# A change to a kernel

A Trainium2 kernel in raw Bass. Each change is traced through the code before it is run; then its result is given, and at the end why.

## The inputs

From the reference program:

~~~python
D_MODEL = 1024
BATCH = 1
SEQ = 1024
DEPTH = 1
DEC_BATCH = 1
DEC_SEQ = 512
PAST_LEN = 128
HEAD_DIM = 64
DA_HEADS = 4
DA_QK = DA_HEADS * 2 * HEAD_DIM
DA_V = DA_HEADS * 2 * HEAD_DIM
WA_Q_HEADS = 8
WA_KV_HEADS = 2
WA_REP = WA_Q_HEADS // WA_KV_HEADS
WA_Q = WA_Q_HEADS * HEAD_DIM
WA_KV = WA_KV_HEADS * HEAD_DIM
WINDOW = 128
BLOCK = 128
C_DA_Q = 0
C_DA_K = C_DA_Q + DA_QK
C_DA_V = C_DA_K + DA_QK
C_WA_Q = C_DA_V + DA_V
C_WA_K = C_WA_Q + WA_Q
C_WA_V = C_WA_K + WA_KV
IN_COLS = C_WA_V + WA_KV
MIX_WIDTH = DA_V + WA_Q
N_BUCKETS = 32
MAX_DISTANCE = 128
N_BIAS_HEADS = DA_HEADS + WA_Q_HEADS
N_EXPERTS = 16
EXPERT_FF = 1024
CAPACITY_FACTOR = 2
RMS_EPS = 1e-6
SUBLN_EPS = 1e-5
kernel_name = "hybrid_diffattn_swa_ec_encoder"
_drawn_inputs = setup_inputs
def setup_inputs(seed: int = 0) -> dict:
    key = jax.random.key(seed)
    ks = jax.random.split(key, 20)
    f32 = jnp.float32
    nrm = lambda k, shape, s: jax.random.normal(k, shape, f32) * s
    return {
        "x_prompt": nrm(ks[0], (BATCH, SEQ, D_MODEL), 1.0),
        "x_sample": nrm(ks[1], (DEC_BATCH, DEC_SEQ, D_MODEL), 1.0),
        "rel_bias": nrm(ks[2], (N_BUCKETS, N_BIAS_HEADS), 0.1),
        "norm1": 1.0 + nrm(ks[3], (DEPTH, D_MODEL), 0.01),
        "w_in": nrm(ks[4], (DEPTH, D_MODEL, IN_COLS), D_MODEL ** -0.5),
        "lam_q1": nrm(ks[5], (DEPTH, HEAD_DIM), 0.1),
        "lam_k1": nrm(ks[6], (DEPTH, HEAD_DIM), 0.1),
        "lam_q2": nrm(ks[7], (DEPTH, HEAD_DIM), 0.1),
        "lam_k2": nrm(ks[8], (DEPTH, HEAD_DIM), 0.1),
        "subln_g": 1.0 + nrm(ks[9], (DEPTH, 2 * HEAD_DIM), 0.01),
        "sink": nrm(ks[10], (DEPTH, WA_Q_HEADS), 0.5),
        "w_o": nrm(ks[11], (DEPTH, MIX_WIDTH, D_MODEL), MIX_WIDTH ** -0.5),
        "norm2": 1.0 + nrm(ks[12], (DEPTH, D_MODEL), 0.01),
        "w_router": nrm(ks[13], (DEPTH, D_MODEL, N_EXPERTS), D_MODEL ** -0.5),
        "w_gate": nrm(ks[14], (DEPTH, N_EXPERTS, D_MODEL, EXPERT_FF), D_MODEL ** -0.5),
        "w_up": nrm(ks[15], (DEPTH, N_EXPERTS, D_MODEL, EXPERT_FF), D_MODEL ** -0.5),
        "w_down": nrm(ks[16], (DEPTH, N_EXPERTS, EXPERT_FF, D_MODEL), EXPERT_FF ** -0.5),
        "final_norm": 1.0 + nrm(ks[17], (D_MODEL,), 0.01),
    }
def setup_inputs(seed=0):
    import zlib
    import numpy as np
    out = dict(_drawn_inputs(seed))
    spreads = {}
    factors = {'norm1': 4.081,
     'lam_q1': 27.413,
     'subln_g': 6.257,
     'sink': 8.0,
     'norm2': 5.886,
     'final_norm': 32.939}
    for name, (base, spread) in spreads.items():
        noise = np.random.default_rng([zlib.crc32(name.encode()), seed]).standard_normal(out[name].shape)
        drawn = base * np.exp(spread * noise) if base else spread * noise
        out[name] = __import__('jax').numpy.asarray(drawn.astype(out[name].dtype))
    for name, factor in factors.items():
        out[name] = (out[name] * factor).astype(out[name].dtype)
    return out
~~~

## The kernel

This version passes the check below. Parts that the changes do not touch are left out, as marked.

~~~python
from contextlib import ExitStack
import math
import numpy as np
import concourse.bass as bass
from concourse import mybir
F32 = mybir.dt.float32
F32R = mybir.dt.float32r
U32 = mybir.dt.uint32
ALU = mybir.AluOpType
ACT = mybir.ActivationFunctionType
AX = mybir.AxisListType
P = 128
D = 1024
KT = D // P
N_PROMPT, N_SAMPLE = 1024, 512
N = N_PROMPT + N_SAMPLE
TILES = N // P
CHUNK = 512
CHUNKS = N // CHUNK
TPC = CHUNK // P
HD = 64
DA_HEADS = 4
WA_PAIRS = 4
IN_COLS = 2304
C_DA_V, C_WA_Q, C_WA_K = 1024, 1536, 2048
SLAB = 256
WINDOW = 128
BUCKETS, MAX_DIST, BIAS_HEADS = 32, 128, 12
DA_ROW = 2 * N_PROMPT
WA_ROW = 4 * P
BIAS_COLS = DA_ROW + WA_ROW
MASKED = -1.0e30
EXPERTS, FF = 16, 1024
CAP_P, CAP_S = 2 * N_PROMPT // EXPERTS, 2 * N_SAMPLE // EXPERTS
SLOTS = CAP_P + CAP_S
HALF_ROW, SAMPLE_ROW = 32, 64
LIST_ROWS = SAMPLE_ROW + EXPERTS
# ... lines 38 to 41 left out
ROUNDS, PROMPT_ROUNDS = TILES // 2, N_PROMPT // P // 2
RMS_EPS, SUBLN_EPS = 1e-6, 1e-5
LAMBDA_INIT = 0.8 - 0.6 * math.exp(-0.3 * 0)
# ... lines 45 to 52 left out
        return stack.enter_context(self.nc.semaphore(name))
def bank(p, b, cols=512, start=0):
    return p.psum[:, b * 512 + start:b * 512 + start + cols]
def transposed_tile(p, b):
    return p.psum[:, b * 512:b * 512 + 1024].rearrange("p (k n) -> p k n", k=KT)
def projections(p):
    nc, d = p.nc, p.dram
# ... lines 60 to 73 stand in the diff
        x_lo = p.sb("x_lo", [P, KT, CHUNK], R, stack=st)
        w_parts = p.sb("w_parts", [P, 2, 2, KT, SLAB], R, stack=st)
        w_hi, w_lo = w_parts[:, :, 0], w_parts[:, :, 1]
        small = p.sb("small", [P, 16], stack=st)
        room = p.mixed[:, :, :].rearrange("p k n -> p (k n)")
        def take(start, *shape):
            dims = dict(zip("abc", shape))
            words = int(np.prod(shape))
            names = " ".join(dims)
            return room[:, start:start + words].rearrange(f"p ({names}) -> p {names}", **dims), start + words
        slab, at = take(0, 2, KT, SLAB)
        q_stage, at = take(at, 2, CHUNK)
# ... lines 86 to 97 stand in the diff
        later_consts = sem("later_consts")
        masked_set = sem("masked_set")
        norm1_loaded = sem("norm1_loaded")
        x_loaded = [sem(f"x_loaded{k}") for k in range(TPC)]
        slab_loaded = [sem(f"slab_loaded{i}") for i in range(2)]
        ident_zeroed = sem("ident_zeroed")
        ident_ready = sem("ident_ready")
# ... lines 105 to 107 left out
        norm1_scaled = sem("norm1_scaled")
        xn_ready = sem("xn_ready")
        x_transposed = sem("x_transposed")
        x_rounded = sem("x_rounded")
        x_split = sem("x_split")
        w_hi_done = sem("w_hi_done")
        w_split = sem("w_split")
        projected = sem("projected")
# ... lines 116 to 118 left out
        bias_made = sem("bias_made")
        bias_kept = sem("bias_kept")
        bias_rows_stored = sem("bias_rows_stored")
        bias_spread = sem("bias_spread")
        lam_step = sem("lam_step")
        lam_exp = sem("lam_exp")
        def ge(eng, s, value):
# ... lines 126 to 139 stand in the diff
                    for t in range(TPC)]
        def used(c, s):
            return GROUPS * c + CREDIT + (groups(s)[-1][0] + 1 if s >= 0 else groups(NS + s)[-1][0] + 1 - GROUPS)
        def w_columns(s):
            return SLAB if s < 8 else P
        with nc.Block() as block:
            @block.sync
            def _(sp):
                def load_x(c, k):
                    t = TPC * c + k
                    ge(sp, x_transposed, 2 * (t - TPC + 1))
                    sp.dma_start(xin[:, k, :], x_v[bass.ds(t, 1)].rearrange("a p n -> (a p) n")
                                 ).then_inc(x_loaded[k], 16)
                def load_slab(c, s):
                    sp.wait_ge(w_split, NS * c + s + 1)
                    kind, col = SLABS[s]
                    if kind == "wq":
                        for g in range(2):
                            for j in range(2):
                                at = j * P + g * HD
                                sp.dma_start(slab[:, s % 2, :, at:at + HD],
                                             w_v[:, :, col + g * 256 + j * HD:col + g * 256 + (j + 1) * HD]
                                             ).then_inc(slab_loaded[s % 2], 16)
                    else:
                        n = w_columns(s)
                        for quarter in range(4):
                            ks = slice(2 * quarter, 2 * quarter + 2)
# ... lines 167 to 177 stand in the diff
                sp.dma_start(p.sink[:, :], d["sink"].partition_broadcast(P)).then_inc(lam_loaded, 16)
                sp.dma_start(p.norm2[:, :], d["norm2"].rearrange("(k p) -> p k", p=P),
# ... lines 180 to 187 stand in the diff
                sp.wait_ge(bias_spread, 16 * BIAS_HEADS)
                sp.wait_ge(later_consts, 16)
            @block.gpsimd
            def _(pool):
                pool.memset(p.minus_half[:, :], -0.5).then_inc(ident_zeroed, 1)
                pool.memset(p.d_eps[:, :], D * RMS_EPS).then_inc(ident_zeroed, 1)
                pool.memset(p.ident[:, :], 0.0).then_inc(ident_zeroed, 1)
                pool.memset(p.o_eps[:, :], P * SUBLN_EPS).then_inc(ident_zeroed, 1)
                pool.wait_ge(ident_zeroed, 4)
                pool.affine_select(out=p.ident[:, :], in_=p.ident[:, :], compare_op=ALU.not_equal, fill=1.0,
                                   base=0, pattern=[[-1, P]], channel_multiplier=1).then_inc(ident_ready, 1)
                def rstd(c, k):
                    t = TPC * c + k
                    pool.wait_ge(squared, t + 1)
                    ge(pool, xn_ready, t - TPC + 1)
                    pool.tensor_tensor(small[:, k:k + 1], small[:, k:k + 1], p.d_eps[:, :], ALU.add
                                       ).then_inc(eps_added, 1)
                    pool.wait_ge(eps_added, t + 1)
                    pool.tensor_tensor(small[:, TPC + k:TPC + k + 1], small[:, k:k + 1], p.minus_half[:, :],
# ... lines 207 to 229 stand in the diff
                            dst = q_v[row, bass.ds(TPC * c, TPC), :, m * P:(m + 1) * P].rearrange("b d q -> d b q")
                            pool.dma_start(dst, q_stage[HD * m:HD * (m + 1), j, :].rearrange("p (b q) -> p b q", q=P)
                                           ).then_inc(q_stored[j], 16)
                over_chunks(pool, body)
                for j in range(2):
                    pool.wait_ge(q_stored[j], 32 * Q_ROWS // 2 * CHUNKS)
            @block.vector
            def _(dve):
                dve.sem_inc(x_split, 4)
                dve.sem_inc(w_split, 2)
                dve.memset(rel[BUCKETS:BUCKETS + 1, :], MASKED).then_inc(masked_set, 1)
                def norm(c, k):
                    dve.wait_ge(rstd_ready, TPC * c + k + 1)
                    dve.scalar_tensor_tensor(xin[:, k, :], xin[:, k, :], small[:, TPC + k:TPC + k + 1], norm1,
                                             ALU.mult, ALU.mult).then_inc(xn_ready, 1)
                def split_xT(c, k):
                    for half in range(2):
                        dve.wait_ge(x_rounded, 2 * (TPC * c + k) + half + 1)
# ... lines 248 to 270 stand in the diff
                    dve.wait_ge(projected, used(c, s - 2))
# ... lines 272 to 290 stand in the diff
                                    own, other = slice(HD * m, HD * (m + 1)), slice(HD * (1 - m), HD * (2 - m))
                                    dst = p.kS[:, 2 * h + m, bass.ds(c * CHUNK, CHUNK)]
                                    last = dve.tensor_tensor(dst[other, :], bank(p, 4 + b)[own, :],
                                                             dst[own, :].bitcast(F32), ALU.subtract)
                                last.then_inc(bank_free[b], 1)
                        if kind == "wk":
                            g, b, use, j = groups(s)[0]
                            for m in range(2):
                                kept += 1
                                dve.wait_ge(part_kept, PARTS * c + kept)
                                own, other = slice(HD * m, HD * (m + 1)), slice(HD * (1 - m), HD * (2 - m))
                                dst = p.wkS[:, m, bass.ds(c * CHUNK, CHUNK)]
                                last = dve.tensor_tensor(dst[other, :], bank(p, 4 + b)[own, :],
                                                         dst[own, :].bitcast(F32), ALU.subtract)
                            last.then_inc(bank_free[b], 1)
                        if kind == "wv":
                            for g, b, use, t in groups(s):
                                kept += 1
                                dve.wait_ge(part_kept, PARTS * c + kept)
# ... lines 310 to 315 stand in the diff
                for i in range(2):
                    act.sem_inc(bank_free[i], 1)
                def square(c, k):
                    t = TPC * c + k
                    act.wait_ge(x_loaded[k], 16 * (c + 1))
                    ge(act, squared, t)
# ... lines 322 to 364 stand in the diff
                                               ).then_inc(bank_free[b], 1)
# ... lines 366 to 393 stand in the diff
                        for i, (lhsT, rhs) in enumerate(passes):
# ... lines 395 to 412 stand in the diff
                        i = s % 2
                        for g, b, use, j in groups(s):
                            cols, toks = slice(j * P, (j + 1) * P), slice(j * P, (j + 1) * P)
                            if kind in ("q", "wq", "k", "wk"):
                                product(b, use, g, c, bank(p, 4 + b), [
                                    (lambda kt: w_hi[:, i, kt, cols], lambda kt: x_hi[:, kt, :]),
# ... lines 419 to 433 stand in the diff
        self.r, self.k = r, k
        self.n = ROUND * r + k
        self.blk = 2 * r + k // 8
        self.differential = k % 2 == 0
        self.row = k % 8 // 2
        self.slot = self.row % 2
        self.stat = k % 8
        self.nth = (ROUND // 2) * r + k // 2
        self.nth_in_slot = 2 * self.blk + self.row // 2
# ... lines 443 to 455 left out
def window_keys(blk):
    right_edge = isinstance(blk, int) and blk in (N_PROMPT // P - 1, TILES - 1)
    first = 0 if at_left_edge(blk) else 1
    return (blk - first) * P, (2 if first == 0 or right_edge else 3) * P
def attention(p):
    nc, d = p.nc, p.dram
    with ExitStack() as st:
# ... lines 463 to 473 left out
        def col(it, name, width=1, at=0):
            c = {"max": 0, "negmax": 2, "sum": 4, "recip": 6, "coef": 8, "sumsq": 9, "rstd": 10}[name] + at
# ... lines 476 to 505 left out
        def ge(eng, s, value):
            if not isinstance(value, int) or value > 0:
                eng.wait_ge(s, value)
        def rounds(eng, step):
# ... lines 510 to 522 left out
        with nc.Block() as block:
            @block.sync
            def _(sp):
# ... lines 526 to 529 left out
                def step(it):
                    ge(sp, q_split, it.n - 1)
                    sp.sem_inc(sp_waits_taken, 1)
                    row = it.row if it.differential else 4 + it.row
                    src = d["q"][row, bass.ds(it.blk, 1)].rearrange("a d n -> (a d) n")
# ... lines 535 to 552 left out
            def _(pool):
                def split_q(it):
                    i = it.k % 2
                    pool.wait_ge(q_rounded, it.n + 1)
                    pool.tensor_tensor(q_parts[:, i, :, 1, :], q_raw[:, i], q_parts[:, i, :, 0, :].bitcast(F32),
                                       ALU.subtract).then_inc(q_split, 1)
                def step(it):
# ... lines 560 to 566 left out
                    pool.tensor_tensor(col(o, "sumsq"), col(o, "sumsq"), p.o_eps[:, :], ALU.add).then_inc(o_eps, 1)
# ... lines 568 to 574 left out
            def _(dve):
                sinks = p.sink[:, :].rearrange("p (m j a) -> p j m a", m=2, a=1)
                negsink = p.negsink[:, :].rearrange("p (m j) -> p j m", m=2)
                def add_bias_and_max(it):
# ... lines 579 to 582 left out
                    else:
# ... lines 584 to 586 left out
                        dve.tensor_copy(logits_wa[:, it.slot, :, 0:1], sinks[:, it.row]).then_inc(sinks_placed, 1)
# ... lines 588 to 602 left out
                    else:
                        dve.scalar_tensor_tensor(col(it, "negmax", 2), col(it, "max", 2), -1.0, negsink[:, it.row, :],
                                                 ALU.mult, ALU.min).then_inc(negmax_ready, 1)
# ... lines 606 to 619 left out
                def combine(it):
# ... lines 621 to 626 left out
                    dve.tensor_scalar(col(it, "coef"), col(it, "sum"), col(it, "recip", 1, 1), p.neglam[:, :],
                                      ALU.mult, ALU.mult).then_inc(coef_ready, 1)
                    dve.wait_ge(coef_ready, it.nth + 1)
                    dve.scalar_tensor_tensor(logits_da[:, it.slot, 0, 0:width], logits_da[:, it.slot, 1, 0:width],
                                             col(it, "coef"), logits_da[:, it.slot, 0, 0:width],
                                             ALU.mult, ALU.add).then_inc(combined, 1)
# ... lines 633 to 644 left out
            def _(act):
                def round_q(it):
# ... lines 647 to 649 left out
                    act.activation(q_parts[:, i, :, 0, :], q_raw[:, i], ACT.Copy).then_inc(q_rounded, 1)
                def evacuate_pT(it):
# ... lines 652 to 654 left out
                    for g in range(2):
                        act.wait_ge(transposed, 2 * it.n + g + 1)
                        dst = pT_da if it.differential else pT_wa
# ... lines 658 to 660 left out
                def square(it):
                    act.wait_ge(pv_done, it.n + 1)
                    act.wait_ge(recip_ready, it.n + 1)
                    ge(act, o_squared, it.nth)
                    act.activation(o_squares[:, :], out_bank(it), ACT.Square, scale=col(it, "recip"),
                                   accum_out=col(it, "sumsq")).then_inc(o_squared, 1)
# ... lines 667 to 676 left out
                def mix(it):
                    act.wait_ge(o_transposed, it.n + 1)
                    row = it.row if it.differential else 4 + it.row
                    act.activation(p.mixed[:, row, bass.ds(it.blk * P, P)], turned_bank(it), ACT.Copy,
                                   scale=p.subg[:, :] if it.differential else 1.0).then_inc(mixed, 1)
# ... lines 682 to 692 left out
            def _(pe):
                def transpose_probs(it):
# ... lines 695 to 702 left out
                    for g in range(2):
                        for b in range(blocks):
                            if it.differential:
                                c = (g * blocks + b) * P
                                src = logits_da[:, it.slot, 0, c:c + P]
                            else:
                                src = logits_wa[:, it.slot, g, 1 + b * P:1 + (b + 1) * P]
                            mm = pe.transpose(bank(p, 4 + g, P, b * P), src, p.ident[:, :])
                        mm.then_inc(transposed, 1)
                def scores(it):
# ... lines 713 to 717 left out
                    for c in range(0, width, 512):
                        w = min(512, width - c)
                        for m in range(2):
                            for part in range(2):
                                k_src = p.kS[:, 2 * it.row + m, k0 + c:k0 + c + w] if it.differential \
                                    else p.wkS[:, m, bass.ds(k0, w)]
                                mm = pe.matmul(bank(p, 2 * m + c // 512, w), q_parts[:, it.k % 2, m, part, :], k_src,
                                               start=(part == 0), stop=(part == 1))
                            if c + w == width:
                                mm.then_inc(scores_ready, 1)
                def transpose_output(it):
                    pe.wait_ge(o_scaled, it.n + 1)
                    ge(pe, mixed, it.n - 1)
                    pe.transpose(turned_bank(it), o_scaled_sb[:, it.k % 4, :], p.ident[:, :]).then_inc(o_transposed, 1)
                def weigh_values(it):
# ... lines 733 to 735 left out
                    if it.differential:
                        for b in range(blocks):
                            if b % (blocks // 2) == 0:
                                pe.wait_ge(pT_ready, 2 * it.n + 1 + b // (blocks // 2))
                            mm = pe.matmul(out_bank(it), pT_da[:, b, :], p.V[:, k0 // P + b, it.row * P:(it.row + 1) * P],
                                           start=(b == 0), stop=(b == blocks - 1))
                    else:
                        for m in range(2):
                            pe.wait_ge(pT_ready, 2 * it.n + 1 + m)
                            for b in range(blocks):
                                v = p.V[:, :, :].rearrange("p t n -> p (t n)")
                                at = (k0 + b * P) * (640 // P) + 512
                                mm = pe.matmul(out_bank(it, m), pT_wa[:, m * blocks + b, :], v[:, bass.ds(at, P)],
                                               start=(b == 0), stop=(b == blocks - 1))
                    mm.then_inc(pv_done, 1)
# ... lines 751 to 759 left out
def output_and_router(p):
# ... lines 761 to 764 left out
    with ExitStack() as st:
# ... lines 766 to 807 left out
        def pairs(eng, step, lags=0):
# ... lines 809 to 817 left out
        def ge(eng, s, value):
            if not isinstance(value, int) or value > 0:
                eng.wait_ge(s, value)
        def rows(v, t):
            return v[bass.ds(t, 1)].rearrange("a p n -> (a p) n")
        with nc.Block() as block:
            @block.sync
            def _(sp):
# ... lines 826 to 850 left out
                for i in range(2):
                    sp.wait_ge(x2_stored[i], 16 * (TILES // 2))
                    sp.wait_ge(xn_stored[i], 16 * (TILES // 2))
            @block.gpsimd
            def _(pool):
                def split_mixed(t, i):
                    pool.wait_ge(mixed_rounded, t + 1)
                    pool.tensor_tensor(mixed_parts[:, i, 1, :, :], p.mixed[:, :, bass.ds(t * P, P)],
                                       mixed_parts[:, i, 0, :, :].bitcast(F32), ALU.subtract).then_inc(mixed_split, 1)
                def step(t, r, i):
# ... lines 861 to 863 left out
                    if there(u):
                        pool.wait_ge(squared, u + 1)
                        pool.tensor_tensor(col(i, 0), col(i, 0), p.d_eps[:, :], ALU.add).then_inc(eps_added, 1)
# ... lines 867 to 871 left out
            def _(pe):
                def product(t, i, c):
# ... lines 874 to 876 left out
                    for j in range(8):
                        if isinstance(t, int) and t == 0 and j % 2 == 0:
                            pe.wait_ge(w_o_split, 4 * c + j // 2 + 1)
                        for k, (a, b) in enumerate(((0, 0), (0, 1), (1, 0))):
                            mm = pe.matmul(bank(p, 2 * i + c), mixed_parts[:, i, a, j, :],
# ... lines 882 to 1011 left out
    at = slice(8 * k, 8 * k + 8)
# ... lines 1013 to 1030 left out
def experts(p):
# ... lines 1032 to 1041 left out
    HALF_KT = KT // 2
# ... lines 1043 to 1085 left out
        x_rounded = sem("x_rounded")
        x_split = sem("x_split")
# ... lines 1088 to 1187 left out
                def split_rest(owner, number, u):
                    for half in range(2):
                        src, _, _ = raw_unit(owner, u, half)
                        ks = slice(HALF_KT * half, HALF_KT * (half + 1))
                        dve.wait_ge(rounded, 2 * number + half + 1)
                        dve.tensor_tensor(parts[:, u % PARTS, 1, ks, :], src,
                                          parts[:, u % PARTS, 0, ks, :].bitcast(F32), ALU.subtract
                                          ).then_inc(split, 1)
# ... lines 1196 to 1306 left out
                def split_rounded(owner, number, u):
                    for half in range(2):
                        src, slot, count = raw_unit(owner, u, half)
                        ks = slice(HALF_KT * half, HALF_KT * (half + 1))
                        if half == 0:
                            act.wait_ge(loaded[slot], 16 * count)
                            past, e = (u - PARTS, owner.e) if u >= PARTS else (u - PARTS + UNITS, owner.e - 1)
                            if past < 8:
                                ge(act, gate_up, 8 * e + past // 2 * 2 + 2)
                            else:
                                ge(act, down, 8 * e + 2 * (past - 8) + 2)
                        act.activation(parts[:, u % PARTS, 0, ks, :], src, ACT.Copy).then_inc(rounded, 1)
# ... lines 1319 to 1512 left out
        p.ident = p.sb("ident", [P, P])
        p.norm2 = p.sb("norm2", [P, KT])
        p.subg = p.sb("subg", [P, 1])
        p.sink = p.sb("sink", [P, 2 * WA_PAIRS])
        p.negsink = p.sb("negsink", [P, 2 * WA_PAIRS])
# ... lines 1518 to 1520 left out
        p.neglam = p.sb("neglam", [P, 1])
# ... lines 1522 to 1527 left out
                p.kS = p.sb("kS", [P, 2 * DA_HEADS, N], F32R, stack=kv)
                p.wkS = p.sb("wkS", [P, 2, N], F32R, stack=kv)
                p.V = p.sb("V", [P, TILES, 640], stack=kv)
# ... lines 1531 to 1536 left out
    half = BUCKETS // 2
# ... lines 1538 to 1544 left out
    onehot = np.zeros((BUCKETS + 1, BIAS_COLS), np.float32)
    rel = np.concatenate([np.arange(DA_ROW) - (N_PROMPT - 1), np.arange(WA_ROW) - (2 * P - 1)])
    onehot[t5_bucket(rel), np.arange(BIAS_COLS)] = 1.0
# ... lines 1548 to 1560 left out
def declare(nc, arrays):
    dram = {k: nc.dram_tensor(f"in_{k}", v.shape, mybir.dt.from_np(v.dtype), kind="ExternalInput").ap()
            for k, v in arrays.items()}
    dram["y"] = nc.dram_tensor("y", (N, D), F32, kind="ExternalOutput").ap()
    dram["da_rows"] = nc.dram_tensor("da_rows", (DA_HEADS, P * DA_ROW), F32, kind="Internal").ap()
    dram["wa_rows"] = nc.dram_tensor("wa_rows", (2 * WA_PAIRS, P * WA_ROW), F32, kind="Internal").ap()
    dram["bias_rows"] = nc.dram_tensor("bias_rows", (BIAS_HEADS, BIAS_COLS), F32, kind="Internal").ap()
    dram["q"] = nc.dram_tensor("q", (8, TILES, HD, 2 * P), F32, kind="Internal").ap()
    dram["x2"] = nc.dram_tensor("x2", (N, D), F32, kind="Internal").ap()
    dram["xn"] = nc.dram_tensor("xn", (N, D), F32, kind="Internal").ap()
# ... lines 1571 to 1580 left out
~~~

## The check

Each version is built for the chip and then run in the instruction-level simulator with its race detector on. The run must end, and the outputs must be finite and agree with the reference within bounds. A version can fail by a data race, a semaphore race, a deadlock, NaN or inf, wrong values, a read of memory that it has not written, or a refusal by the build. The simulator fills memory that was never written with NaN and refuses most reads of bytes that still belong to an earlier tile. The race detector takes semaphore waits and drains, with what follows from them, as order. Queue order serves between TensorE's matmuls and transposes, except in the row-tile case below; on another engine it does not order a compute instruction's write after an earlier compute instruction's read, whatever the distance. It also counts as data races, when nothing orders them, two engines on one PSUM bank and 32-partition quadrant, reads included; two matmuls from different row tiles of one tiling mode into one bank and quadrant; and two Pool instructions in which different Q7 cores both read or both write the same 16 partitions, the cores being counted from each operand's start partition. A wait on an engine's compute instruction covers its earlier compute instructions. Most reads of SBUF or PSUM bytes last written under another tensor's name are refused, padding included.

## Change 1, to the kernel above

~~~diff
--- before.py
+++ after.py
@@ -60,14 +60,15 @@
     w_v = d["w_in"].rearrange("(k p) n -> p k n", p=P)
     x_v = d["x"].rearrange("(t p) n -> t p n", p=P)
     q_v = d["q"]
-    SLABS = [("q", 0), ("q", 256), ("k", 512), ("k", 768), ("wq", C_WA_Q), ("wq", C_WA_Q + P),
-             ("v", C_DA_V), ("v", C_DA_V + SLAB), ("wk", C_WA_K), ("wv", C_WA_K + P)]
+    SLABS = [("v", C_DA_V), ("v", C_DA_V + SLAB), ("q", 0), ("q", 256), ("k", 512), ("k", 768),
+             ("wq", C_WA_Q), ("wq", C_WA_Q + P), ("wk", C_WA_K), ("wv", C_WA_K + P)]
     NS = len(SLABS)
     Q_ROWS = 8
     BANK_USES = (13, 12)
     GROUPS = sum(BANK_USES)
     CREDIT = GROUPS
     PARTS = 2 * 4 + 2 + 4
+    BIAS_AFTER = {2: (0, 1), 3: (2, 3), 4: (4,)}
     with ExitStack() as st:
         R = F32R
         x_hi = p.sb("x_hi", [P, KT, CHUNK], R, stack=st)
@@ -86,12 +87,13 @@
         xin, at = take(at, TPC, D)
         squares, at = take(at, D)
         norm1, at = take(at, D)
-        scratch = p.V[:, :, :].rearrange("p t n -> p (t n)")
-        onehot = scratch[0:BUCKETS + 1, 0:BIAS_COLS]
-        bias_rows = scratch[0:BIAS_HEADS, BIAS_COLS:2 * BIAS_COLS]
-        lamv = scratch[:, 2 * BIAS_COLS:2 * BIAS_COLS + 4 * HD].rearrange("p (i n) -> p i n", i=4)
-        lam_products = scratch[:, 2 * BIAS_COLS + 4 * HD:2 * BIAS_COLS + 6 * HD]
-        rel = scratch[0:BUCKETS + 1, 2 * BIAS_COLS + 6 * HD:2 * BIAS_COLS + 6 * HD + BIAS_HEADS]
+        lamv, at = take(at, 4, HD)
+        lam_products, at = take(at, 2 * HD)
+        rel, at = take(at, BIAS_HEADS)
+        rel = rel[0:BUCKETS + 1, :]
+        scratch = p.V[:, TPC:TILES, :].rearrange("p t n -> p (t n)")
+        bias_rows = scratch[0:BIAS_HEADS, 0:BIAS_COLS]
+        onehot = scratch[0:BUCKETS + 1, BIAS_COLS:2 * BIAS_COLS]
         sem = lambda name: p.sem(name, st)
         consts_loaded = sem("consts_loaded")
         lam_loaded = sem("lam_loaded")
@@ -126,14 +128,13 @@
             if not isinstance(value, int) or value > 0:
                 eng.wait_ge(s, value)
         def over_chunks(eng, body):
-            with eng.Fori(0, CHUNKS - 1) as c:
-                body(c, True)
-            body(CHUNKS - 1, False)
+            for c in range(CHUNKS):
+                body(c, c < CHUNKS - 1)
         def groups(s):
-            if s < 6:
-                return [(2 * s + j, j, s, j) for j in range(2)]
+            if s < 2:
+                return [(4 * s + t, t % 2, 2 * s + t // 2, t) for t in range(TPC)]
             if s < 8:
-                return [(12 + 4 * (s - 6) + t, t % 2, 6 + 2 * (s - 6) + t // 2, t) for t in range(TPC)]
+                return [(8 + 2 * (s - 2) + j, j, 4 + (s - 2), j) for j in range(2)]
             if s == 8:
                 return [(20, 0, 10, 0)]
             return [(21 + t, (t + 1) % 2, (10 + (t + 1) // 2) if (t + 1) % 2 == 0 else 10 + t // 2, t)
@@ -167,11 +168,13 @@
                             sp.dma_start(slab[:, s % 2, ks, 0:n], w_v[:, ks, col:col + n]
                                          ).then_inc(slab_loaded[s % 2], 16)
                 load_x(0, 0)
+                sp.dma_start(norm1, d["norm1"].partition_broadcast(P)).then_inc(norm1_loaded, 16)
+                load_slab(0, 0)
+                for k in range(1, TPC):
+                    load_x(0, k)
+                load_slab(0, 1)
                 sp.dma_start(onehot, d["onehot"]).then_inc(consts_loaded, 16)
                 sp.dma_start(rel[0:BUCKETS, :], d["rel_bias"]).then_inc(consts_loaded, 16)
-                sp.dma_start(norm1, d["norm1"].partition_broadcast(P)).then_inc(norm1_loaded, 16)
-                for k in range(1, TPC):
-                    load_x(0, k)
                 for i, name in enumerate(("lam_q1", "lam_k1", "lam_q2", "lam_k2")):
                     sp.dma_start(lamv[:, i, :], d[name].partition_broadcast(P)).then_inc(lam_loaded, 16)
                 sp.dma_start(p.subg[:, :], d["subln_g"].rearrange("(p a) -> p a", a=1)).then_inc(lam_loaded, 16)
@@ -180,8 +183,9 @@
                              allow_slow_non_contiguous=True).then_inc(later_consts, 16)
                 def body(c, more):
                     for s in range(NS):
-                        load_slab(c, s)
-                        if s == 1 and more:
+                        if c or s >= 2:
+                            load_slab(c, s)
+                        if s == 2 and more:
                             for k in range(TPC):
                                 load_x(c + 1, k)
                 over_chunks(sp, body)
@@ -207,23 +211,26 @@
                                        ALU.pow).then_inc(rstd_ready, 1)
                 for k in range(TPC):
                     rstd(0, k)
-                pool.wait_ge(bias_kept, BIAS_COLS // 512)
-                pool.dma_start(d["bias_rows"], bias_rows).then_inc(bias_rows_stored, 16)
-                pool.wait_ge(bias_rows_stored, 16)
-                for h in range(BIAS_HEADS):
-                    if h < DA_HEADS:
-                        dst = d["da_rows"][h].rearrange("(p c) -> p c", c=DA_ROW)
-                        src = d["bias_rows"][h, 0:DA_ROW]
-                    else:
-                        dst = d["wa_rows"][h - DA_HEADS].rearrange("(p c) -> p c", c=WA_ROW)
-                        src = d["bias_rows"][h, DA_ROW:BIAS_COLS]
-                    pool.dma_start(dst, src.partition_broadcast(P)).then_inc(bias_spread, 16)
+                def spread_bias():
+                    pool.wait_ge(bias_kept, BIAS_COLS // 512)
+                    pool.dma_start(d["bias_rows"], bias_rows).then_inc(bias_rows_stored, 16)
+                    pool.wait_ge(bias_rows_stored, 16)
+                    for h in range(BIAS_HEADS):
+                        if h < DA_HEADS:
+                            dst = d["da_rows"][h].rearrange("(p c) -> p c", c=DA_ROW)
+                            src = d["bias_rows"][h, 0:DA_ROW]
+                        else:
+                            dst = d["wa_rows"][h - DA_HEADS].rearrange("(p c) -> p c", c=WA_ROW)
+                            src = d["bias_rows"][h, DA_ROW:BIAS_COLS]
+                        pool.dma_start(dst, src.partition_broadcast(P)).then_inc(bias_spread, 16)
                 def body(c, more):
                     for row in range(Q_ROWS):
                         if row == Q_ROWS // 2 and more:
                             for k in range(TPC):
                                 rstd(c + 1, k)
-                        s = row // 2 if row < 4 else row // 2 + 2
+                        if row == Q_ROWS // 2 and c == 0:
+                            spread_bias()
+                        s = row // 2 + 2 if row < 4 else row // 2 + 4
                         _, b, use, j = groups(s)[row % 2]
                         pool.wait_ge(bank_free[b], BANK_USES[b] * c + use + 2)
                         for m in range(2):
@@ -248,23 +255,18 @@
                         ks, cols = slice(4 * half, 4 * half + 4), slice(k * P, (k + 1) * P)
                         dve.tensor_tensor(x_lo[:, ks, cols], transposed_tile(p, 2 * (k % 2))[:, ks, :],
                                           x_hi[:, ks, cols].bitcast(F32), ALU.subtract).then_inc(x_split, 1)
-                dve.wait_ge(norm1_loaded, 16)
-                dve.tensor_scalar(norm1, norm1, math.sqrt(D), None, ALU.mult).then_inc(norm1_scaled, 1)
-                dve.wait_ge(norm1_scaled, 1)
-                for k in range(TPC):
-                    norm(0, k)
-                dve.wait_ge(lam_loaded, 16 * 6)
-                for i in range(2):
-                    dve.tensor_tensor_reduce(lam_products[:, HD * i:HD * (i + 1)], lamv[:, 2 * i, :],
-                                             lamv[:, 2 * i + 1, :], 1.0, 0.0, ALU.mult, ALU.add,
-                                             small[:, 8 + i:9 + i]).then_inc(lam_step, 1)
-                dve.wait_ge(lam_exp, 1)
-                dve.tensor_scalar(p.neglam[:, :], small[:, 11:12], small[:, 10:11], LAMBDA_INIT,
-                                  ALU.subtract, ALU.subtract).then_inc(lam_step, 1)
-                dve.tensor_scalar(p.subg[:, :], p.subg[:, :], math.sqrt(P) * (1.0 - LAMBDA_INIT), None,
-                                  ALU.mult).then_inc(lam_step, 1)
-                dve.tensor_scalar(p.negsink[:, :], p.sink[:, :], -1.0, None, ALU.mult).then_inc(lam_step, 1)
-                dve.wait_ge(consts_loaded, 16 * 2)
+                def lambdas():
+                    dve.wait_ge(lam_loaded, 16 * 6)
+                    for i in range(2):
+                        dve.tensor_tensor_reduce(lam_products[:, HD * i:HD * (i + 1)], lamv[:, 2 * i, :],
+                                                 lamv[:, 2 * i + 1, :], 1.0, 0.0, ALU.mult, ALU.add,
+                                                 small[:, 8 + i:9 + i]).then_inc(lam_step, 1)
+                    dve.wait_ge(lam_exp, 1)
+                    dve.tensor_scalar(p.neglam[:, :], small[:, 11:12], small[:, 10:11], LAMBDA_INIT,
+                                      ALU.subtract, ALU.subtract).then_inc(lam_step, 1)
+                    dve.tensor_scalar(p.subg[:, :], p.subg[:, :], math.sqrt(P) * (1.0 - LAMBDA_INIT), None,
+                                      ALU.mult).then_inc(lam_step, 1)
+                    dve.tensor_scalar(p.negsink[:, :], p.sink[:, :], -1.0, None, ALU.mult).then_inc(lam_step, 1)
                 def split_rest(c, s):
                     n = w_columns(s)
                     dve.wait_ge(w_hi_done, NS * c + s + 1)
@@ -272,19 +274,33 @@
                     dve.tensor_tensor(w_lo[:, s % 2, :, 0:n], slab[:, s % 2, :, 0:n],
                                       w_hi[:, s % 2, :, 0:n].bitcast(F32), ALU.subtract).then_inc(w_split, 1)
                 def body(c, more):
-                    split_rest(c, 0)
-                    for k in range(TPC):
-                        split_xT(c, k)
+                    if c == 0:
+                        dve.wait_ge(norm1_loaded, 16)
+                        dve.tensor_scalar(norm1, norm1, math.sqrt(D), None, ALU.mult).then_inc(norm1_scaled, 1)
+                        dve.wait_ge(norm1_scaled, 1)
+                        norm(0, 0)
+                        split_rest(0, 0)
+                        norm(0, 1)
+                        for k in range(TPC):
+                            split_xT(0, k)
+                            if k + 2 < TPC:
+                                norm(0, k + 2)
+                    else:
+                        split_xT(c, TPC - 1)
                     kept = 0
                     for s in range(NS):
                         kind, _ = SLABS[s]
-                        if more and 0 <= s - 3 < TPC:
-                            norm(c + 1, s - 3)
+                        if c == 0 and s == 1:
+                            lambdas()
+                        if more and 0 <= s - 4 < TPC:
+                            norm(c + 1, s - 4)
                         if s < NS - 1:
                             split_rest(c, s + 1)
+                        elif more:
+                            split_rest(c + 1, 0)
                         if kind == "k":
                             for g, b, use, j in groups(s):
-                                h = 2 * (s - 2) + j
+                                h = 2 * (s - 4) + j
                                 for m in range(2):
                                     kept += 1
                                     dve.wait_ge(part_kept, PARTS * c + kept)
@@ -310,6 +326,8 @@
                                 dst = p.V[:, bass.ds(TPC * c + t, 1), 512:640]
                                 dve.tensor_tensor(dst, bank(p, 4 + b, P, P).unsqueeze(1), dst, ALU.add
                                                   ).then_inc(bank_free[b], 1)
+                                if more and t:
+                                    split_xT(c + 1, t - 1)
                 over_chunks(dve, body)
             @block.scalar
             def _(act):
@@ -322,43 +340,50 @@
                     ge(act, rstd_ready, t)
                     act.activation(squares, xin[:, k, :], ACT.Square, accum_out=small[:, k:k + 1]
                                    ).then_inc(squared, 1)
-                for k in range(TPC):
-                    square(0, k)
-                    for n in ((), (0, 1), (2, 3), (4,))[k]:
-                        act.wait_ge(bias_made, n + 1)
-                        act.activation(bias_rows[:, n * 512:(n + 1) * 512], bank(p, 6 + n % 2)[0:BIAS_HEADS, :],
-                                       ACT.Copy).then_inc(bias_kept, 1)
-                act.wait_ge(lam_step, 2)
-                act.activation(small[:, 10:12], small[:, 8:10], ACT.Exp).then_inc(lam_exp, 1)
-                act.wait_ge(bias_rows_stored, 16)
-                act.wait_ge(lam_step, 3)
+                def keep_bias(n):
+                    act.wait_ge(bias_made, n + 1)
+                    act.activation(bias_rows[:, n * 512:(n + 1) * 512], bank(p, 6 + n % 2)[0:BIAS_HEADS, :],
+                                   ACT.Copy).then_inc(bias_kept, 1)
+                def round_xT(c, k):
+                    if c:
+                        act.wait_ge(projected, CREDIT + GROUPS * (c - 1) + groups(NS - 1)[k][0] + 1)
+                    for half in range(2):
+                        act.wait_ge(x_transposed, 2 * (TPC * c + k) + half + 1)
+                        ks, cols = slice(4 * half, 4 * half + 4), slice(k * P, (k + 1) * P)
+                        act.activation(x_hi[:, ks, cols], transposed_tile(p, 2 * (k % 2))[:, ks, :], ACT.Copy
+                                       ).then_inc(x_rounded, 1)
                 def split_rounded(c, s):
                     n = w_columns(s)
                     act.wait_ge(slab_loaded[s % 2], 64 * (NS // 2 * c + s // 2 + 1))
                     act.wait_ge(projected, used(c, s - 2))
                     act.activation(w_hi[:, s % 2, :, 0:n], slab[:, s % 2, :, 0:n], ACT.Copy).then_inc(w_hi_done, 1)
                 def body(c, more):
-                    split_rounded(c, 0)
-                    act.wait_ge(projected, used(c, -1))
-                    for k in range(TPC):
-                        for half in range(2):
-                            act.wait_ge(x_transposed, 2 * (TPC * c + k) + half + 1)
-                            ks, cols = slice(4 * half, 4 * half + 4), slice(k * P, (k + 1) * P)
-                            act.activation(x_hi[:, ks, cols], transposed_tile(p, 2 * (k % 2))[:, ks, :], ACT.Copy
-                                           ).then_inc(x_rounded, 1)
+                    if c == 0:
+                        square(0, 0)
+                        split_rounded(0, 0)
+                        for k in range(1, TPC):
+                            square(0, k)
+                            round_xT(0, k - 1)
+                    if c == 1:
+                        act.wait_ge(bias_rows_stored, 16)
                     for s in range(NS):
                         kind, _ = SLABS[s]
-                        if more and 0 <= s - 2 < TPC:
-                            square(c + 1, s - 2)
-                        if s < NS - 1:
-                            split_rounded(c, s + 1)
+                        if more and 0 <= s - 3 < TPC:
+                            square(c + 1, s - 3)
+                        if c == 0 and s == 1:
+                            act.wait_ge(lam_step, 2)
+                            act.activation(small[:, 10:12], small[:, 8:10], ACT.Exp).then_inc(lam_exp, 1)
                         if s == NS - 1:
                             for i in range(2):
                                 act.wait_ge(q_stored[i], 32 * (Q_ROWS // 2 * c + Q_ROWS // 2))
+                        if 0 < s < NS - 1:
+                            split_rounded(c, s + 1)
+                        elif s and more:
+                            split_rounded(c + 1, 0)
                         for g, b, use, j in groups(s):
                             act.wait_ge(projected, CREDIT + GROUPS * c + g + 1)
                             if kind in ("q", "wq"):
-                                row = 2 * s + j if kind == "q" else 4 + 2 * (s - 4) + j
+                                row = 2 * (s - 2) + j if kind == "q" else 4 + 2 * (s - 6) + j
                                 if row // 2:
                                     act.wait_ge(q_stored[j], 32 * (Q_ROWS // 2 * c + row // 2))
                                 act.activation(q_stage[:, j, :], bank(p, 4 + b), ACT.Copy, scale=HD ** -0.5
@@ -366,28 +391,37 @@
                             elif kind in ("k", "wk"):
                                 for m in range(2):
                                     own = slice(HD * m, HD * (m + 1))
-                                    dst = p.kS[:, 2 * (2 * (s - 2) + j) + m, bass.ds(c * CHUNK, CHUNK)] \
+                                    dst = p.kS[:, 2 * (2 * (s - 4) + j) + m, bass.ds(c * CHUNK, CHUNK)] \
                                         if kind == "k" else p.wkS[:, m, bass.ds(c * CHUNK, CHUNK)]
                                     act.activation(dst[own, :], bank(p, 4 + b)[own, :], ACT.Copy
                                                    ).then_inc(part_kept, 1)
                             elif kind == "v":
-                                act.activation(p.V[:, bass.ds(TPC * c + j, 1), (s - 6) * SLAB:(s - 5) * SLAB],
+                                act.activation(p.V[:, bass.ds(TPC * c + j, 1), s * SLAB:(s + 1) * SLAB],
                                                bank(p, 4 + b, SLAB).unsqueeze(1), ACT.Copy).then_inc(bank_free[b], 1)
+                                if s == 0 and j == 0:
+                                    round_xT(c, TPC - 1)
+                                    split_rounded(c, 1)
                             else:
                                 act.activation(p.V[:, bass.ds(TPC * c + j, 1), 512:640],
                                                bank(p, 4 + b, P).unsqueeze(1), ACT.Copy).then_inc(part_kept, 1)
+                                if more and j:
+                                    round_xT(c + 1, j - 1)
+                        if c == 0 and s in BIAS_AFTER:
+                            for n in BIAS_AFTER[s]:
+                                keep_bias(n)
                 over_chunks(act, body)
             @block.tensor
             def _(pe):
                 pe.sem_inc(projected, CREDIT)
-                pe.wait_ge(consts_loaded, 16 * 2)
-                pe.wait_ge(masked_set, 1)
-                for n in range(BIAS_COLS // 512):
+                pe.wait_ge(ident_ready, 1)
+                def make_bias(n):
+                    if n == 0:
+                        pe.wait_ge(consts_loaded, 16 * 2)
+                        pe.wait_ge(masked_set, 1)
                     if n >= 2:
                         pe.wait_ge(bias_kept, n - 1)
-                    pe.matmul(bank(p, 6 + n % 2)[0:BIAS_HEADS, :], rel[:, :], onehot[:, n * 512:(n + 1) * 512],
+                    pe.matmul(bank(p, 6 + n % 2)[0:BIAS_HEADS, :], rel, onehot[:, n * 512:(n + 1) * 512],
                               start=True, stop=True).then_inc(bias_made, 1)
-                pe.wait_ge(ident_ready, 1)
                 def product(b, use, g, c, out, passes):
                     pe.wait_ge(bank_free[b], BANK_USES[b] * c + use + 1)
                     for kt in range(KT):
@@ -395,18 +429,20 @@
                             mm = pe.matmul(out, lhsT(kt), rhs(kt), start=(kt == 0 and i == 0),
                                            stop=(kt == KT - 1 and i == len(passes) - 1))
                     mm.then_inc(projected, 1)
+                def transpose_x(c, k):
+                    t = TPC * c + k
+                    pe.wait_ge(xn_ready, t + 1)
+                    dst = transposed_tile(p, 2 * (k % 2))
+                    for kt in range(KT):
+                        if kt % 4 == 0:
+                            pe.wait_ge(x_split, 2 * t + kt // 4 + 1)
+                        mm = pe.transpose(dst[:, kt, :], xin[:, k, kt * P:(kt + 1) * P], p.ident[:, :])
+                        if kt % 4 == 3:
+                            mm.then_inc(x_transposed, 1)
                 def body(c, more):
-                    for k in range(TPC):
-                        t = TPC * c + k
-                        pe.wait_ge(xn_ready, t + 1)
-                        dst = transposed_tile(p, 2 * (k % 2))
-                        for kt in range(KT):
-                            if kt % 4 == 0:
-                                pe.wait_ge(x_split, 2 * t + kt // 4 + 1)
-                            mm = pe.transpose(dst[:, kt, :], xin[:, k, kt * P:(kt + 1) * P], p.ident[:, :])
-                            if kt % 4 == 3:
-                                mm.then_inc(x_transposed, 1)
-                    pe.wait_ge(x_split, 2 * TPC * (c + 1) + 4)
+                    if c == 0:
+                        transpose_x(0, 0)
+                        transpose_x(0, 1)
                     for s in range(NS):
                         kind, _ = SLABS[s]
                         pe.wait_ge(w_split, NS * c + s + 3)
@@ -419,15 +455,26 @@
                                     (lambda kt: w_hi[:, i, kt, cols], lambda kt: x_lo[:, kt, :]),
                                     (lambda kt: w_lo[:, i, kt, cols], lambda kt: x_hi[:, kt, :])])
                             elif kind == "v":
+                                if s == 0:
+                                    pe.wait_ge(x_split, 2 * (TPC * c + j + 1) + 4)
                                 product(b, use, g, c, bank(p, 4 + b, SLAB), [
                                     (lambda kt: x_hi[:, kt, toks], lambda kt: w_hi[:, i, kt, :]),
                                     (lambda kt: x_hi[:, kt, toks], lambda kt: w_lo[:, i, kt, :]),
                                     (lambda kt: x_lo[:, kt, toks], lambda kt: w_hi[:, i, kt, :])])
+                                if s == 0 and j == 0 and c == 0:
+                                    transpose_x(c, 2)
+                                if s == 0 and j == (1 if c == 0 else 0):
+                                    transpose_x(c, TPC - 1)
                             else:
                                 out = bank(p, 4 + b, 2 * P).rearrange("p (h n) -> p h n", h=2)
                                 product(b, use, g, c, out, [
                                     (lambda kt: x_hi[:, kt, toks], lambda kt: w_parts[:, i, :, kt, 0:P]),
                                     (lambda kt: x_lo[:, kt, toks], lambda kt: w_parts[:, i, :, kt, 0:P])])
+                                if more and j:
+                                    transpose_x(c + 1, j - 1)
+                        if c == 0 and s in BIAS_AFTER:
+                            for n in BIAS_AFTER[s]:
+                                make_bias(n)
                 over_chunks(pe, body)
 class Item:
     def __init__(self, r, k):
~~~

### Trace

1. Hunks in order.
 - SLABS puts the two v slabs first; `BIAS_AFTER` is new.
 - lamv, lam_products and rel move into `room` (p.mixed); bias_rows and onehot move to `p.V[:, TPC:TILES]`.
 - `over_chunks` is unrolled, and `groups` is renumbered.
 - SP loads slabs 0 and 1 early; `load_x(c+1)` moves to s == 2.
 - Pool: `spread_bias` runs inside row 4 of chunk 0, with s = row//2+2 or +4.
 - DVE: `lambdas` moves to s == 1, norms to s-4, `split_rest(c+1, 0)` to s == 9, and `split_xT(c+1, t-1)` into wv.
 - ACT: `keep_bias` and `round_xT` are new; the waits on bias_rows_stored and lam_step 3 are altered.
 - PE: `make_bias` and `transpose_x` are interleaved with products in banks 0-3, 6 and 7.

2. Space. In `room`: slab 4096, q_stage to 5120, xin to 9216, squares to 10240, norm1 to 11264, lamv to 11520, lam_products to 11648, rel to 11660. The mixed rows hold 8 × 1536 = 12288 words. Scratch is 8 × 640 = 5120 = 2 × 2560, an exact fit. bias_rows lies on V tiles 4-7 and onehot on tiles 8-11. rel rows 0-31 come by DMA, and row 32 by `dve.memset(rel[BUCKETS:BUCKETS + 1, :], MASKED)`, a start on a quadrant edge. `make_bias(0)` waits for both. All 33 rows are written before they are read.

3. Group numbers. s=0: g 0-3, uses 0,0,1,1. s=1: g 4-7, uses 2,2,3,3. s=2..7: g 8-19, uses 4-9. s=8: g 20, bank use 10. s=9: g 21-24, b 1,0,1,0, uses 10,11,11,12. Bank 0 has 13 uses and bank 1 has 12, matching BANK_USES. Each use gives one bank_free: ACT for v and q, DVE for k, wk and wv. A product waits for all earlier uses, so increments from the two engines cannot stand in for one another.

4. Index maps. q rows: 2*(s-2)+j gives 0-3, wq gives 4+2*(s-6)+j = 4-7, and Pool inverts this (row 4 gives s=6). k heads 2*(s-4)+j are 0-3. V columns s*SLAB are 0-512. part_kept still runs k, wk, wv: 8+2+4 = 14.

5. Chunk 0 start, a deadlock candidate. ACT: square0, w_hi 0, square1, round0, square2, round1, square3, round2. DVE: norm0, split_rest 0 (w_split 3), norm1, split0, norm2, split1, norm3, split2, split3. PE: transposes 0 and 1 on credit 4, then w_split >= 3 and x_split >= 6 (split0), product g0, then transpose 2 with xn_ready >= 3 and x_split 5, 6. ACT round2 waits on that transpose, which needs only norm2, and norm2 needs square2, issued before round1. Product g1 needs x_split 8 (split1); transpose 3 needs norm3, and square3 precedes round2. Product g2 needs bank_free[0] >= 2 from ACT's evacuation of g0, issued after round2. Then comes round3, and g3 needs x_split 12. No cycle.

6. `lambdas` at s=1. DVE waits for lam_exp; ACT reaches its s=1 after evacuating g3, which needs only split3. ACT waits for lam_step 2, sets lam_exp, then runs `split_rounded(0, 2)`: projected >= 29, and slab 2 loaded after w_split 3. The removed wait for lam_step 3 was not what protected lamv inside V, since the wait for lam_step 2 before it already covered both reductions that read lamv; lamv now sits in room, and nothing in this block writes there again.

7. Bias. PE makes 0 and 1 after its s=2, 2 and 3 after s=3, and 4 after s=4. ACT keeps them after the same s. `make_bias(2)` wants bias_kept 1, kept in ACT's s=2. PE's s=3 wants w_split 6, whose w_hi is issued in ACT's s=2 before the evacuations. Banks 6 and 7 have no other user here.

8. Can Pool block ACT? At row 4 Pool needs squares 4-7, issued at ACT s=3..6. square(1,1) at s=4 wants rstd_ready 5; Pool gets there once rows 0-3 are staged, at ACT s=3. At s=6 row 4 wants q_stored[0] >= 64, rows 0 and 2. At s=7 row 6 wants 96, after Pool passes `spread_bias`, which needs only bias_kept 5 and its own DMA. It proceeds.

9. Overwriting bias_rows and onehot. Chunk 1 writes V tiles 4-7; ACT first executes `act.wait_ge(bias_rows_stored, 16)`. The broadcasts read DRAM. Chunk 2 overwrites onehot; PE read it in chunk 0, and ACT's bias_made and projected waits follow those reads. Both are ordered.

10. x_hi across chunks, the riskiest place. `round_xT(c+1, k)` waits for projected >= 25+25c+21+k+1, the wv product of token block k. That product reads only toks k, and all full-width readers (s <= 8) are earlier on PE. x_lo is written by DVE after x_rounded, so it inherits the wait. In chunk 1, g0 wants x_split 14 = 4+2·5, g1 16, g2 18 and g3 20, so each reads a block after its split.

11. The wv stage. PE: t0, t1, transpose(c+1,0), t2, transpose(c+1,1), t3, transpose(c+1,2). The last wants x_split 13, 14 for c=0: split of tile 4, which DVE runs after wv t=1 and which rests on round_xT(1,0) in ACT's t=1. Product t3 wants t1's bank, freed by DVE before that split. Product t2 wants t0's bank, likewise. In chunk 1, DVE's first item, split of tile 7, waits for ACT's round after g0; g0's bank was freed by DVE's wv t3, and transpose 7 follows g0 on PE with norm(1,3) from s=7. No cycle. The last chunk skips the `more` branches, and its tile 11 goes through the same path.

12. Weight slots. `split_rounded(1,0)` at s=9 needs the slab loaded after w_split 11 = 2+9 (split of s=8) and projected through g20. DVE's `split_rest(1,0)` comes after s=9's own split; PE's chunk 1 wants 13 = 2+11. Slab 1 of chunk 1 loads at w_split 12. Every slot is released by its last reader.

13. xin. load_x(c+1,k) waits for the previous transpose of slot k; tile 3's is in PE s=0, before SP's request at s=2 matters. Transposes of adjacent tiles alternate banks 0-1 and 2-3, and x_split for t-2 guards them by half, hence by bank. small columns are guarded by rstd_ready and xn_ready.

14. Weighing. No fault emerged. The riskiest new access is ACT writing x_hi for the next chunk while wv products run, closed by `act.wait_ge(projected, CREDIT + GROUPS * (c - 1) + groups(NS - 1)[k][0] + 1)`. The residual risk is a missed cycle in the interleaving. The forecast is a pass.

Verdict before the run: it passes the check (chance of passing: 87 in 100).

### Result

The version passed the check. It also gave the right result on a Trainium2 chip.

## Why change 1 passed

A near version deadlocked:

~~~text
DeadlockException: Deadlock detected!
simulate(): machine quiescent with 13 timeline(s) still parked — deadlock:
  Core 0: PE waits for DVE, DVE waits for ACT, ACT waits for PE.
  The program has branches, so an instruction said to be still to come may never run.
  Core 0: PE is stuck at I-1303 (EventSemaphore, just before kernel.py:429): w_split (Sem122) is 4 and must be >= 5. DVE I-436 (TensorTensor, kernel.py:274) would add 1, but comes 4 instructions after I-431, where DVE is stuck; 27 more instructions would add to it.
[cut]
~~~

From that version to this one:

~~~diff
--- before.py
+++ after.py
@@ -371,4 +371,7 @@
                         if more and 0 <= s - 3 < TPC:
                             square(c + 1, s - 3)
+                        if c == 0 and s == 1:
+                            act.wait_ge(lam_step, 2)
+                            act.activation(small[:, 10:12], small[:, 8:10], ACT.Exp).then_inc(lam_exp, 1)
                         if s == NS - 1:
                             for i in range(2):
@@ -407,7 +410,4 @@
                             for n in BIAS_AFTER[s]:
                                 keep_bias(n)
-                        if c == 0 and s == 2:
-                            act.wait_ge(lam_step, 2)
-                            act.activation(small[:, 10:12], small[:, 8:10], ACT.Exp).then_inc(lam_exp, 1)
                 over_chunks(act, body)
             @block.tensor
~~~

The tightest place is the lambda exchange at s == 1 of chunk 0. On DVE, `lambdas()` stands before `split_rest(c, s + 1)` and waits `dve.wait_ge(lam_exp, 1)`. ACT must therefore issue the Exp before it waits for any product that needs slab 2. The line `if c == 0 and s == 1:` before `split_rounded(0, 2)` does that: ACT gets there once g0 to g3 are evacuated. Its `act.wait_ge(lam_step, 2)` needs only DVE's two reductions, which precede the wait on lam_exp.

The near version put the Exp at the end of ACT's s == 2, after its evacuations and `keep_bias`. ACT would then wait first for g8, `projected` >= 34. PE's s == 2 waits for w_split >= 0 + 2 + 3 = 5. The message shows w_split at 4, the credit of 2 plus slabs 0 and 1, and the missing increment is DVE's I-436, 4 instructions past I-431. DVE's stop at I-431 is likely the lam_exp wait, and ACT's likely the g8 wait; the message names neither semaphore. The cycle PE, DVE, ACT is the message's. The deciding rule comes from the code: each engine takes its waits in program order. Moving the Exp removes the cycle. The chip result for this version is stated; none is shown for the near version.

The trace in hindsight. Step 6 decided it: it follows DVE's wait for lam_exp to ACT's Exp before `split_rounded(0, 2)`, and recounts as projected >= 25 + 3 + 1 = 29, with slab 2 loaded after w_split 3. It did not say how little room there was: an Exp after g8 closes a cycle. Step 14 called the x_hi write the riskiest access; that line holds, but the near failure was elsewhere. Steps 5, 8 and 11 found no cycle; step 14 left the doubt of a missed one, which the run settles for the simulator and the stated chip result for that run. Step 2's room of 12288 words rests on the left-out shape of p.mixed.

To carry over. When a two-way exchange between engines is moved into a pipelined loop, check that the answering engine issues its reply before it waits for work that the asking engine produces only after the exchange.
